# A change to a kernel

A Trainium2 kernel in raw Bass. Each change is traced through the code before it is run; then its result is given, and at the end why.

## The inputs

From the reference program:

~~~python
D_MODEL = 1024
BATCH = 1
SEQ = 512
DEPTH = 2
GRID_W = 64
CTX_LEN = 256
N_HEADS = 8
QK_NOPE = 64
QK_ROPE = 32
V_HEAD = 64
Q_LORA = 384
KV_LORA = 256
W_ATTN_IN = Q_LORA + KV_LORA + QK_ROPE
ATTN_SCALE = 1.0 / math.sqrt(QK_NOPE + QK_ROPE)
Q_BLOCK = 128
ROPE_THETA = 10000.0
FOURIER_GROUPS = 6
FOURIER_GROUP_W = 64
W_FOURIER = FOURIER_GROUPS * FOURIER_GROUP_W
SSM_GROUP_W = 16
SSM_GROUPS = 24
SSM_STATE = 64
W_SSM = SSM_GROUPS * SSM_GROUP_W
W_IN = W_ATTN_IN + W_FOURIER + W_SSM
N_BRANCH = 3
D_FF = 4 * D_MODEL
EPS = 1e-6
kernel_name = "hybrid_mla_fnet_s5_prefix_block"
~~~

The reference program's inputs, by name, type and shape:

~~~text
x: float32 [1, 512, 1024]
c: float32 [1, 1024]
ctx: float32 [1, 256, 1024]
c_ctx: float32 [1024]
ada_w: float32 [2, 1024, 6144]
ada_b: float32 [2, 6144]
ln1: float32 [2, 1024]
ln2: float32 [2, 1024]
w_in: float32 [2, 1024, 1440]
q_norm: float32 [2, 384]
w_uq: float32 [2, 384, 768]
kv_norm: float32 [2, 256]
w_ukv: float32 [2, 256, 1024]
ssm_a_re: float32 [2, 2, 24, 64]
ssm_a_im: float32 [2, 2, 24, 64]
ssm_log_step: float32 [2, 2, 24]
ssm_b_re: float32 [2, 2, 24, 64, 16]
ssm_b_im: float32 [2, 2, 24, 64, 16]
ssm_c_re: float32 [2, 2, 24, 16, 64]
ssm_c_im: float32 [2, 2, 24, 16, 64]
ssm_d: float32 [2, 384]
w_glu: float32 [2, 384, 384]
b_glu: float32 [2, 384]
w_br_attn: float32 [2, 512, 1024]
w_br_fourier: float32 [2, 384, 1024]
w_br_ssm: float32 [2, 384, 1024]
w_gate: float32 [2, 1024, 3072]
b_gate: float32 [2, 3072]
w_out: float32 [2, 1024, 1024]
w_mlp1: float32 [2, 1024, 4096]
w_mlp2: float32 [2, 4096, 1024]
final_norm: float32 [1024]
~~~

## The kernel

This version passes the check below. Parts that the changes do not touch are left out, as marked.

~~~python
from contextlib import ExitStack
import numpy as np
import concourse.bass as bass
from concourse import mybir
F32 = mybir.dt.float32
F32R = mybir.dt.float32r
ALU = mybir.AluOpType
ACT = mybir.ActivationFunctionType
AXX = mybir.AxisListType.X
P = 128
D = 1024
KD = D // P
# ... lines 13 to 18 left out
KQ, KKV = QL // P, KVL // P
SCALE = 1.0 / float(np.sqrt(NOPE + ROPE))
GROUPS, GP, NS = 24, 16, 64
CH = 8
NC = TOK // CH
NCL, NCC = LAT // CH, CTX // CH
SCAN_LOW = ((2, 2, 2, 3, 4), (18, 18, 18, 18, 18))
SCAN_EARLY = 64
SCAN_FOLD = (25, 48)
SCAN_LATE = 56
HL, HC = LAT // 2 + 1, CTX // 2 + 1
TWINS, ALONE = 62, 4
FOLDS = 3 * (TWINS + ALONE)
FOLD_ROWS = ((0, 96), (96, FOLDS))
FOLD_TWINS = (96, 3 * TWINS - 96)
FOLD_BANK = ((3, 2), (1, 2))
LINE_BANKS = (((1, 0), (1, 512), (0, 0), (0, 512)), ((0, 0), (0, 512), (2, 512), (3, 512)))
EPS = 1e-6
N_IN, N_GATES, N_BRANCH, N_OUT, QUARTERS = 12, 24, 10, 8, 4
N_PAIRS = 4
GATES, BRANCHES = N_IN, N_IN + N_GATES + N_PAIRS
OUTS = BRANCHES + N_BRANCH
MLP = OUTS + N_OUT
N_TILES = MLP + QUARTERS * 16
ENDS = (2, 5, 9)
TURN = (0, 3, 1, 2)
VALUES_PAIR = (2, 3)
def slots(l):
    before, between = 16, 5 - (l == 0)
    gates = [("gate", k) for k in range(2 - l, N_GATES)]
    return (gates[:before - 1] + [("y", i) for i in range(3)] + gates[before - 1:before - 1 + between]
            + [("glu", o) for o in range(3)] + gates[before - 1 + between:]
            + [("key", 0), ("query", 0), ("query", 1)])
RAW_SLOTS, W_SLOTS = 2, 4
ADA_TILES = 48
ADA_BLOCKS = ADA_TILES // 8
ADA_FIRST, ADA_MIXER = 2, ADA_BLOCKS
ADA_GAPS = {(0, 2): (6, 7), (1, 1): (8, 9), (1, 2): (11,)}
ADA_MLP = (10,)
ADA_SPREAD = {(0, 2): (2, 7), (1, 1): (2, 7), (1, 2): (2, 5)}
ADA_AFTER = {3: 2, 4: 3, 5: 4, 6: 5, 8: 5, 9: 7, 10: 6, 11: 8}
MLP_STEPS = 8 * len(ADA_MLP)
S5_PARTS = 6
SG = GROUPS // S5_PARTS
MLP_ADA, MLP_IN, MLP_OUT = 3, 24, 40
FIRST_STORES = {15: (("out", 0), ("out", 1)), 16: (("out", 2), ("kernel", 0), ("kernel", 1)),
                17: (("out", 3), ("out", 4), ("kernel", 2), ("kernel", 3)),
                18: (("out", 5), ("kernel", 4), ("kernel", 5))}
IN_PAIRS = ((0, 1, 2, 0, 1, 2, 0, 1, 2, 0, 1, 0), (0, 1, 2, 0, 1, 2, 0, 1, 0, 2, 3, 1))
FIRST_GATE = (1, 3)
KEY_SUMS = (3, 0)
def gate_tile(k):
    return GATES + k
def pair_tile(h2):
# ... lines 73 to 78 stand in the diff
        self.sem, self.book, self.new = sem, book, {}
        self.n, self.body, self.first = 0, None, 0
    def mark(self, key, by=1):
        self.n += by
        self.new[key] = (self.n, self.body)
        return by
    def at(self, key, turn=0):
        n, body = self.book.get(key, (1, None))
        if body is not None:
            n = turn * self.book["loop", body] + n
        return n
    def start_loop(self, name):
        self.body, self.first = name, self.n
    def end_loop(self, turns):
        k = self.n - self.first
        self.new["loop", self.body] = k
        self.n += (turns - 1) * k
        self.body = None
def build(nc, A, out, book):
    ctx = ExitStack()
    with ctx:
        BASE = 1152
        EXTRA, CONST = BASE, BASE + 15744
        RING = CONST + 8640
        HREG = RING + (RAW_SLOTS + 2 * W_SLOTS) * KD * P * 4
        REST = HREG + 2 * KD * TOK * 4
        def at(name, off, shape, dt=F32):
            return nc.alloc_sbuf_tensor_at(name, shape, dt, offset=off)
        place = [CONST]
        def const(name, shape):
            t = at(name, place[0], shape)
            n = 4
            for s in shape[1:]:
                n *= s
            place[0] += -(-n // 32) * 32
            assert place[0] <= RING
            return t
        early = const("early", [P, EARLY[-1]])
        def part(i):
            return early[:, EARLY[i]:EARLY[i + 1]]
        cvec = part(0).rearrange("p (k c) -> p k c", c=2)
        rates = part(1).rearrange("p (i g) -> p i g", g=GROUPS)
        terms = part(1).rearrange("p (a c g) -> p a c g", a=2, c=2)
        ada_b = part(2).rearrange("p (l t) -> p l t", l=DEPTH)
        ln = part(3).rearrange("p (l w k) -> p l w k", l=DEPTH, w=2)
        ident = part(4)
        ones = const("ones", [P, P])
        rope = const("rope", [P, TOK])
        ada = const("ada", [P, DEPTH, ADA_TILES, 2])
        gain = const("gain", [P, DEPTH, 2, KD, 2])
        fnorm = const("fnorm", [P, KD])
        qkn = const("qkn", [P, DEPTH, KQ + KKV])
        b_gate = const("b_gate", [P, DEPTH, 3 * KD])
# ... lines 132 to 197 left out
        root = rest("root", 6144, [P, TOK // 64])
        diag = rest("diag", 12288, [P, TOK])
# ... lines 200 to 242 left out
                    + [HREG + 4096 * j for j in (3, 4, 5, 9, 10, 11)] + [REST + 105472, REST + 109568])
        ada_first = [at(f"ada_first{j}", o, [P, D]) for j, o in enumerate(first_at)]
        ada_mixer = [at(f"ada_mixer{j}", o, [P, D]) for j, o in enumerate(
            [EXTRA + 4096 * j for j in range(3)])]
        ada_gap = [at(f"ada_gap{j}", o, [P, D]) for j, o in enumerate(
            [HREG + 6144 + 4096 * j for j in range(4)] + [HREG + 30720 + 4096 * j for j in range(4)]
            + [REST + 86016 + 4096 * j for j in range(6)] + [EXTRA, EXTRA + 4096])]
        ada_mlp = [at(f"ada_mlp{j}", EXTRA + 4096 * j, [P, D]) for j in range(2)]
        rows_first = rest("rows_first", 7168, [P, 2, 256])
        rows_mixer = at("rows_mixer", EXTRA + 12288, [P, 256])
        rows_mlp = rest("rows_mlp", W + 26496, [P, 256])
        rows_gap = at("rows_gap", EXTRA + 14336, [P, 256])
        ps = ctx.enter_context(nc.psum_tensor("ps", [P, 4, 1024], F32))
        def dram(name, shape):
            return nc.dram_tensor(name, shape, F32, kind="Internal").ap()
        bin_d = dram("bin_d", (P, GROUPS * 2 * P))
        cout_d = dram("cout_d", (DEPTH, P, GROUPS * 2 * P))
        toep_d = dram("toep_d", (DEPTH, P, GROUPS, P))
        zs_d = dram("zs_d", (DEPTH, 3, P, TOK))
        y_d = (dram("y_d0", (GROUPS, GP, CH, NC)), dram("y_d1", (GROUPS, GP, CH, NCL)))
        g_d = (dram("g_d0", (N_GATES, P, TOK)), dram("g_d1", (N_GATES, P, LAT)))
        x_d = dram("x_d", (P, KD, TOK))
        signals = []
        def signal(name):
            signals.append(Signal(ctx.enter_context(nc.semaphore(name)), book.setdefault(name, {})))
            signals[-1].name = name
            return signals[-1]
        consts_in = signal("consts_in")
        early_in = signal("early_in")
        ada_used = signal("ada_used")
        ada_row = signal("ada_row")
        ada_turned = signal("ada_turned")
        ada_ready = signal("ada_ready")
        silu_ready = signal("silu_ready")
        w_turn = signal("w_turn")
        w_split = signal("w_split")
        w_used = signal("w_used")
        ones_ready = signal("ones_ready")
        ada_full = [signal(f"ada_full{u}") for u in range(16)]
        raw_full = [signal(f"raw_full{u}") for u in range(RAW_SLOTS)]
        prep_loaded = signal("prep_loaded")
        prep_c_loaded = signal("prep_c_loaded")
        prep_act = signal("prep_act")
        prep_dve = signal("prep_dve")
        prep_pe = signal("prep_pe")
        bin_stored = signal("bin_stored")
        c_stored = [signal(f"c_stored{j}") for j in range(3)]
        v_stored = [signal(f"v_stored{j}") for j in range(2)]
        x_part = [signal(f"x_part{j}") for j in range(4)]
        x_in = signal("x_in")
        x_spilled = signal("x_spilled")
        sq_ready = signal("sq_ready")
        sq_used = signal("sq_used")
        sq_summed = signal("sq_summed")
# ... lines 297 to 302 stand in the diff
        lo_ready = signal("lo_ready")
        in_act = signal("in_act")
        in_dve = signal("in_dve")
        ropes = signal("ropes")
        sn_sq = signal("sn_sq")
        sn_hi = signal("sn_hi")
        sn_lo = signal("sn_lo")
        sn_used = signal("sn_used")
        sn_root = signal("sn_root")
        sn_scale = signal("sn_scale")
        dft_in = signal("dft_in")
        fr_a = signal("fr_a")
        fr_pq = signal("fr_pq")
        fr_b = signal("fr_b")
        fr_odd = signal("fr_odd")
        fr_evac = signal("fr_evac")
        fr_moved = signal("fr_moved")
        zs_stored = signal("zs_stored")
        us_in = signal("us_in")
        bint_in = signal("bint_in")
        cout_in = signal("cout_in")
        toep_in = signal("toep_in")
        glu_w_in = signal("glu_w_in")
        bu_done = signal("bu_done")
        bu_act = signal("bu_act")
        bu_dve = signal("bu_dve")
        scan = signal("scan")
        snat_act = signal("snat_act")
        snat_dve = signal("snat_dve")
        y_done = signal("y_done")
        y_evac = signal("y_evac")
        y_stored = [signal(f"y_stored{i}") for i in range(3)]
        y_in = [signal(f"y_in{i}") for i in range(3)]
        y_skip = signal("y_skip")
        gelu = signal("gelu")
        glu_done = signal("glu_done")
        glu_sig = signal("glu_sig")
        os_ready = signal("os_ready")
        vw_in = [signal(f"vw_in{j}") for j in range(2)]
        z_hi = signal("z_hi")
        z_lo = signal("z_lo")
        q_done = signal("q_done")
        q_hi = signal("q_hi")
        q_lo = signal("q_lo")
        k_done = signal("k_done")
        k_hi = signal("k_hi")
        k_lo = signal("k_lo")
        kr_split = signal("kr_split")
        v_done = signal("v_done")
        v_act = signal("v_act")
        sc_done = signal("sc_done")
        nmax_ready = signal("nmax_ready")
        exp_ready = signal("exp_ready")
        rsum_ready = signal("rsum_ready")
# ... lines 357 to 368 left out
        br_dve = signal("br_dve")
# ... lines 370 to 388 left out
            return ps[lo:hi, p % 4, :].rearrange("p (h c) -> p h c", h=2)[:, :, 0:n // 2]
        def halved(v, n):
            return v if n <= 512 else v.rearrange("p (h c) -> p h c", h=2)
        def product(pe, p, w, kts, xh, xl, n, first, last):
            ins = None
            for i, (kw, kx) in enumerate(kts):
                for j, (ww, xx) in enumerate(((whi, xh), (whi, xl), (wlo, xh))):
                    for h, a, b in halves_of(n):
                        ins = pe.matmul(bank(p, h, a, b), ww[:, w % W_SLOTS, kw * P:(kw + 1) * P],
                                        xx[:, kx, a:b], start=(first and i == 0 and j == 0),
                                        stop=(last and i == len(kts) - 1 and j == 2))
            return ins
        def high_step(pe, p, w, k, n):
            for ww in (whi, wlo):
                for h, a, b in halves_of(n):
                    pe.matmul(bank(p, h, a, b), ww[:, w % W_SLOTS, k * P:(k + 1) * P], hh[:, k, a:b],
                              start=(k == 0 and ww is whi), stop=False)
        def low_step(pe, p, w, k, n):
            for h, a, b in halves_of(n):
                ins = pe.matmul(bank(p, h, a, b), whi[:, w % W_SLOTS, k * P:(k + 1) * P], hl[:, k, a:b],
                                start=False, stop=(k == KD - 1))
            return ins
        def product_step(pe, p, w, k, xh, xl, n):
            return product(pe, p, w, [(k, k)], xh, xl, n, k == 0, k == KD - 1)
        def mlp_pairs(l):
            return 3 if l == 0 else 4
        def mlp_first(l):
            return 2 if l == 0 else 3
        def pt_slot(l, h2, g):
            return ((TOK if l == 0 else LAT) // 256 * h2 + g + 1) % 2
        def wait_w(pe, t):
            pe.wait_ge(w_split.sem, 2 * (t + 1))
        def norm_pair(key):
            return 1 if key == (DEPTH, 1) else 3
        def pe_sums(pe, key, n, between=()):
            p = norm_pair(key)
            pe.wait_ge(sq_used.sem, sq_used.at((key, KD - 2)))
            for b in range(n // P):
                pe.matmul(ps[:, p, 2 * b:2 * b + 2], sqa[:, b * P:b * P + P], ones[:, 0:2],
                          start=(b == 0), stop=False, skip_group_check=True)
            for u in between:
                pe_ada(pe, u)
            pe.wait_ge(sq_ready.sem, sq_ready.at((key, KD - 1)))
            for b in range(n // P):
                ins = pe.matmul(ps[:, p, 2 * b:2 * b + 2], sqt[:, (KD - 1) % 2, b * P:b * P + P], ones[:, 0:2],
                                start=False, stop=True, skip_group_check=True)
            ins.then_inc(sq_summed.sem, sq_summed.mark(key))
        def pe_norm(pe, key, n):
            steps = [8 * i + u for i in ADA_GAPS.get(key, ()) for u in range(8)]
            first, second = ADA_SPREAD.get(key, (0, 0))
            pe_sums(pe, key, n, steps[:first])
            for u in steps[first:second]:
                pe_ada(pe, u)
            pe_spread(pe, key, n)
# ... lines 443 to 449 stand in the diff
        pick = ident[:, :].rearrange("p (j s) -> p j s", s=32)[:, :, 0:2]
        def ada_home(i):
            if i < ADA_FIRST:
                o = ps[:, 2, 512 * i:512 * i + 512]
                return o[:, 0:256], rows_first[:, i], o[:, 256:272]
            if i < ADA_MIXER:
                return ps[:, 3, 768:1024], rows_mixer[:, :], ps[:, 3, 768:784]
            c = 256 + 16 * (i - ADA_MIXER)
            if i in ADA_MLP:
                return ps[:, 3, 0:256], rows_mlp[:, :], ps[:, 3, c:c + 16]
            if i in ADA_GAPS[0, 2]:
                return ((ps[:, 2, 0:256], rows_mlp[:, :], ps[:, 3, c:c + 16]) if i == ADA_GAPS[0, 2][0] else
                        (ps[:, 2, 512:768], rows_gap[:, :], ps[:, 3, c:c + 16]))
            if i in ADA_GAPS[1, 1]:
                return ((ps[:, 2, 0:256], rows_mixer[:, :], ps[:, 3, 768:784]) if i == ADA_GAPS[1, 1][0] else
                        (ps[:, 2, 512:768], rows_gap[:, :], ps[:, 3, 784:800]))
            return ps[:, 3, 512:768], rows_mixer[:, :], ps[:, 3, 768:784]
        def ada_slot(s):
            if s < 8 * ADA_FIRST:
                return ada_first[s], s // 2
            s -= 8 * ADA_FIRST
            if s < 8 * (ADA_MIXER - ADA_FIRST):
                return ada_mixer[s % 3], s % 3
            i = s // 8 + ADA_FIRST
            s %= 8
            if i in ADA_MLP:
                return ada_mlp[s % 2], s % 2
            for blocks in ADA_GAPS.values():
                if i in blocks:
                    s += 8 * blocks.index(i)
            return ada_gap[s], s
        def pe_ada(pe, s):
            i, u = divmod(s, 8)
            sums = ada_home(i)[0]
            w, slot = ada_slot(s)
            pe.wait_ge(ada_full[slot].sem, ada_full[slot].at(s | 1 if s < 8 * ADA_FIRST else s))
            for j in range(4):
                ins = pe.matmul(sums[32 * j:32 * j + 32], svec[:, u, :], w[:, 256 * j:256 * j + 256],
                                start=(u == 0), stop=(u == 7))
            ins.then_inc(ada_used.sem, ada_used.mark(s))
        def pe_turn(pe, i):
            _, rows, o = ada_home(i)
            o = o.rearrange("p (q j c) -> p q j c", q=2, c=2)
            pe.wait_ge(ada_row.sem, ada_row.at(i))
            for q in range(2):
                ins = pe.matmul(o[:, q], rows[:, q * P:(q + 1) * P], pick, start=True, stop=True, skip_group_check=True)
            ins.then_inc(ada_turned.sem, ada_turned.mark(i))
        def act_rows(act, i):
            sums, rows, _ = ada_home(i)
            act.wait_ge(ada_used.sem, ada_used.at(8 * i + 7))
            if i in ADA_AFTER:
                act.wait_ge(ada_turned.sem, ada_turned.at(ADA_AFTER[i]))
            act.copy(rows, sums).then_inc(ada_row.sem, ada_row.mark(i))
# ... lines 503 to 520 left out
        def pe_half(pe, l, h):
# ... lines 522 to 527 left out
            for j in range(2):
                for ri in range(2):
                    ins = pe.transpose(half_bank(l, h)[:, (2 * j + ri) * P:(2 * j + ri + 1) * P],
                                       s5[l].bin[c % len(s5[l].bin)][:, ri, 2 * (h % 2) + j].rearrange("p s q -> p (s q)"), ident[:, :])
# ... lines 532 to 567 left out
        def store_outputs(sp, l, c):
            u = c % len(s5[l].cz)
            sp.wait_ge(prep_dve.sem, prep_dve.at((l, "out", c)))
            sp.dma_start(cout_d[l].rearrange("p (r g s) -> p r g s", r=2, g=GROUPS)[:, :, SG * c:SG * c + SG, :],
                         s5[l].cz[u][:, :, :, 1:CH + 1, :].rearrange("p r g a b -> p r g (a b)")).then_inc(
                             c_stored[u].sem, c_stored[u].mark((l, c), 16))
        def store_kernels(sp, l, c):
            u = c % 2
            sp.wait_ge(prep_act.sem, prep_act.at((l, "v", c)))
            for j in range(SG):
                v = s5[l].vsb[32 * j:32 * j + GP, u, 0:P]
                window = bass.AP(v.tensor, v.offset, [v.ap[0], (GP, CH), (1, P)])
                sp.dma_start(toep_d[l].rearrange("(r p) g f -> p r g f", p=GP)[:, :, SG * c + j, :], window).then_inc(
# ... lines 581 to 595 left out
        def sines(act, l):
# ... lines 597 to 599 left out
            act.activation(abuf[:, 9, :], abuf[:, 7, :], ACT.Sin, scale=0.5).then_inc(
                prep_act.sem, prep_act.mark((l, "sin")))
        def pe_layer(pe, l):
            n, ncl = (TOK, NC) if l == 0 else (LAT, NCL)
            t0 = l * N_TILES
# ... lines 605 to 706 left out
            else:
                for k in range(KD):
                    first_tiles(range(2), k)
                for i in ADA_GAPS[1, 1]:
# ... lines 711 to 724 left out
                pe.wait_ge(ada_ready.sem, ada_ready.at(ADA_GAPS[1, 1][-1]))
# ... lines 726 to 771 left out
            def project(p, h2, block, xs, m, first, last):
                w = (t0 + pair_tile(h2)) % W_SLOTS
                hi, lo = (v[:, w, block * P:block * P + P] for v in (whi, wlo))
                for i, (ww, xx) in enumerate(((hi, xs[0]), (hi, xs[1]), (lo, xs[0]))):
                    for a, b in spans(m):
                        ins = pe.matmul(ps[:, p, a:b], ww, xx[:, a:b], start=(first and i == 0), stop=(last and i == 2))
# ... lines 778 to 851 left out
            def branch(seq):
# ... lines 853 to 856 left out
                if seq >= 4:
                    pe.wait_ge(br_dve.sem, br_dve.at((l, (seq - 4) // 3, (seq - 4) % 3)))
# ... lines 859 to 879 left out
            for h2 in range(4):
# ... lines 881 to 922 left out
                for u, (j, b) in enumerate(units):
# ... lines 924 to 936 left out
                    for c in kb:
                        ins = pe.transpose(ps[:, 2, c * P:c * P + P], pr[:, u % 3, c * P:c * P + P], ident[:, :])
# ... lines 939 to 960 left out
            w = t0 + OUTS
            for m in range(3):
                wait_w(pe, w + m)
            pe.wait_ge(br_dve.sem, br_dve.at((l, KD - 1, 1)))
# ... lines 965 to 978 left out
            for t in range(QUARTERS * 16):
                q, m = divmod(t, 16)
                pairs = mlp_pairs(l)
                if l == 0 and t == 2:
                    pe.wait_ge(ada_row.sem, ada_row.at(ADA_GAPS[0, 2][-1]))
                if l and t == 3:
                    pe.wait_ge(ada_ready.sem, ada_ready.at(ADA_GAPS[1, 2][0]))
# ... lines 986 to 992 left out
                if t == early - 1:
# ... lines 994 to 1002 left out
                    if l:
                        pe_turn(pe, ADA_GAPS[1, 2][0])
# ... lines 1005 to 1015 left out
                if l == 0:
                    step = t - MLP_ADA
                    if 0 <= step <= MLP_STEPS and step % 8 == 0:
                        for i in ADA_MLP[step // 8 - 1:step // 8] if step else ADA_GAPS[0, 2]:
# ... lines 1020 to 1031 left out
                pe.wait_ge(prep_act.sem, prep_act.at((1, "v", S5_PARTS - 1)))
            pe_norm(pe, (l + 1, 1), n)
        block = ctx.enter_context(nc.Block())
        @block.tensor
        def _(pe):
            pe.wait_ge(ones_ready.sem, ones_ready.at(1))
            pe.wait_ge(silu_ready.sem, silu_ready.at(0))
            for s in range(4):
                pe_ada(pe, s)
            pe_sums(pe, (0, 1), TOK)
            pe_ada(pe, 4)
            pe_ada(pe, 5)
            pe_spread(pe, (0, 1), TOK)
            pe_ada(pe, 6)
            pe_ada(pe, 7)
            pe_turn(pe, 0)
            for l in range(DEPTH):
                pe_layer(pe, l)
        w_main = A["w_main"]
        n_all = DEPTH * N_TILES
        @block.sync
        def _(sp):
            def load_ada(step):
                w, slot = ada_slot(step)
                sp.dma_start(w[:], A["ada_w"][step]).then_inc(ada_full[slot].sem, ada_full[slot].mark(step, 16))
            def load_w(t):
                if t >= RAW_SLOTS:
                    sp.wait_ge(w_split.sem, 2 * (t - RAW_SLOTS + 1))
                sp.dma_start(raw[:, t % RAW_SLOTS, :], w_main[t]).then_inc(raw_full[t % RAW_SLOTS].sem, 16)
            for j in range(4):
                sp.dma_start(x[:, 2 * j:2 * j + 2, :], A["x_t"][:, 2 * j:2 * j + 2, :]).then_inc(
                    x_part[j].sem, x_part[j].mark(0, 16))
            for step in range(KD // 2):
                load_ada(step)
            load_w(0)
            for step in range(KD // 2, KD):
                load_ada(step)
            load_w(1)
            for step in range(KD, 2 * KD):
                load_ada(step)
            for t in range(2, n_all):
                load_w(t)
                for what, c in FIRST_STORES.get(t, ()):
                    (store_outputs if what == "out" else store_kernels)(sp, 0, c)
                late = t - (MLP + MLP_OUT + 6)
                if 0 <= late < 2 * S5_PARTS and late % 2 == 0:
                    store_outputs(sp, 1, late // 2)
                    store_kernels(sp, 1, late // 2)
                if t == BRANCHES + RAW_SLOTS - 1:
                    for u in range(3):
                        sp.wait_ge(g_stored[u].sem, g_stored[u].at((0, N_GATES - 3 + u)))
                    sp.wait_ge(w_used.sem, w_used.at(gate_tile(N_GATES - 1)))
                    for step in range(8 * ADA_FIRST, 8 * ADA_MIXER):
                        if step >= 8 * ADA_FIRST + 3:
# ... lines 1086 to 1092 stand in the diff
                    else:
                        sp.wait_ge(br_dve.sem, br_dve.at((key[0], KD - 1, 2)))
                    if key == (1, 1):
                        for j in range(2):
                            sp.wait_ge(c_stored[j].sem, c_stored[j].at((1, S5_PARTS - 2 + j)))
                            sp.wait_ge(v_stored[j].sem, v_stored[j].at((1, S5_PARTS - 2 + j)))
                    for i in ADA_GAPS[key]:
                        for u in range(8):
                            load_ada(8 * i + u)
                step = t - (MLP + MLP_ADA + 2)
                if t < N_TILES and 0 <= step < MLP_STEPS:
                    if step < 2:
                        sp.wait_ge(ada_used.sem, ada_used.at(8 * ADA_GAPS[0, 2][-1] + 6 + step))
                    else:
                        sp.wait_ge(ada_used.sem, ada_used.at(8 * ADA_MLP[(step - 2) // 8] + (step - 2) % 8))
                    load_ada(8 * ADA_MLP[step // 8] + step % 8)
        @block.gpsimd
        def _(pool):
            def split(t0, u, i):
                pool.wait_ge(raw_full[u % 2].sem, i * 32 + 16 * (u // 2 + 1))
                if t0:
                    pool.wait_ge(w_used.sem, i * 4 + (u - 3))
                pool.sem_inc(w_turn.sem, 1)
                pool.tensor_scalar(whi[:, u, :], raw[:, u % 2, :], 1.0, 0.0, ALU.mult, ALU.add).then_inc(
                    w_split.sem, 1)
                pool.wait_ge(w_split.sem, i * 8 + (2 * u + 1))
                pool.tensor_tensor(wlo[:, u, :], raw[:, u % 2, :], whi[:, u, :].bitcast(F32), ALU.subtract).then_inc(
                    w_split.sem, 1)
            for u in range(W_SLOTS):
                split(False, u, 0)
            with pool.Fori(1, n_all // W_SLOTS) as i:
                for u in range(W_SLOTS):
                    split(True, u, i)
        def act_square(act, key, n, k):
            l, w = key
            if w == 2:
                act.wait_ge(x_add.sem, x_add.at((l, k)))
            elif l:
                act.wait_ge(x_add.sem, x_add.at((l - 1, "mlp", QUARTERS - 1, k)))
            elif k % 2 == 0:
                act.wait_ge(x_part[k // 2].sem, x_part[k // 2].at(0))
            if k >= 2:
                act.wait_ge(sq_used.sem, sq_used.at((key, max(k - 2, 1))))
            act.activation(sqt[:, k % 2, 0:n], x[:, k, 0:n], ACT.Square).then_inc(
                sq_ready.sem, sq_ready.mark((key, k)))
        def act_squares(act, key, n):
            for k in range(KD):
                act_square(act, key, n, k)
        def act_root(act, key, n):
            act.wait_ge(sq_summed.sem, sq_summed.at(key))
            act.activation(root[:, 0:n // 64], ps[:, norm_pair(key), 0:n // 64], ACT.Sqrt, bias=eps_col[:, 0:1],
                           scale=1.0 / D).then_inc(rms_ready.sem, rms_ready.mark(key))
        def act_norm(act, l, w, n):
# ... lines 1146 to 1151 stand in the diff
                act_hi(act, l, w, n, k)
            if (l, w) == (1, 1):
                act.wait_ge(bin_stored.sem, bin_stored.at(S5_PARTS - 1))
            if (l, w) in ADA_GAPS:
                for i in ADA_GAPS[l, w]:
                    act_rows(act, i)
        def act_hi(act, l, w, n, k):
            at_ = ada_tile(0 if w == 1 else 3, k)
            act.wait_ge(nt_ready.sem, nt_ready.at((l, w, k)))
            for s, (a, b) in enumerate(spans(n)):
                ins = act.activation(hh[:, k, a:b], nt[:, k % 2, a:b], ACT.Identity, bias=ada[:, l, at_, s:s + 1])
            ins.then_inc(hi_ready.sem, hi_ready.mark((l, w, k)))
        def act_layer(act, l):
            n, ncl = (TOK, NC) if l == 0 else (LAT, NCL)
            if l == 0:
                for k in range(KD // 2):
                    act_hi(act, 0, 1, TOK, k)
                act_rows(act, 1)
                for k in range(KD // 2, KD):
                    act_hi(act, 0, 1, TOK, k)
                for dst, name in ((b_gate, "b_gate"), (qkn, "qkn"), (b_glu, "b_glu"), (ssm_d, "ssm_d"),
                                  (fnorm, "fnorm"), (rope, "rope")):
                    act.dma_start(dst[:], A[name]).then_inc(consts_in.sem, consts_in.mark(0, 16))
                load_c(act, 0)
            else:
                act_norm(act, l, 1, TOK)
            act.wait_ge(lo_ready.sem, lo_ready.at((l, 1, KD - 1)))
            if l == 1:
                act.wait_ge(ada_turned.sem, ada_turned.at(ADA_GAPS[1, 1][-1]))
                act.dma_start(x_d, x[:, :, :]).then_inc(x_spilled.sem, x_spilled.mark(l, 16))
                act.wait_ge(x_spilled.sem, x_spilled.at(l))
                for j in range(2):
                    act.wait_ge(c_stored[j].sem, c_stored[j].at((1, S5_PARTS - 2 + j)))
                    act.wait_ge(v_stored[j].sem, v_stored[j].at((1, S5_PARTS - 2 + j)))
                act.dma_start(bint[:].rearrange("p g r s -> p (g r s)"), bin_d).then_inc(
                    bint_in.sem, bint_in.mark(l, 16))
            def evacuate(i, dst, p):
                act.wait_ge(w_used.sem, w_used.at(l * N_TILES + i))
                m = TOK if i < 6 else n
                act.copy(halved(dst[:, 0:m], m), pair(p, m)).then_inc(in_act.sem, in_act.mark((l, i)))
            def square(j):
                src, m = (zkv[:, j], TOK) if j < KKV else (zq[:, j - KKV], n)
                act.activation(sq_s[:, j, 0:m], src[:, 0:m], ACT.Square).then_inc(sn_sq.sem, sn_sq.mark((l, j)))
            def square_high(j):
                src, m = (zkv[:, j], TOK) if j < KKV else (zq[:, j - KKV], n)
                act.activation(sq_hi[j][:, 0:m], src[:, 0:m], ACT.Square).then_inc(sn_hi.sem, sn_hi.mark((l, j)))
            def act_halves(c):
                act_half(act, 0, 2 * c)
                act_half(act, 0, 2 * c + 1)
            def store_inputs():
                act.wait_ge(in_dve.sem, in_dve.at((l, 2)))
                act.dma_start(zs_d[l].rearrange("i p f -> p i f"), zs[:].rearrange("p i s c -> p i (s c)")).then_inc(
                    zs_stored.sem, zs_stored.mark(l, 16))
# ... lines 1205 to 1209 left out
            def key_root():
                act.wait_ge(sn_used.sem, sn_used.at((l, 1)))
                act.activation(rs_s[:, :], ps[:, KEY_SUMS[l], 0:TOK], ACT.Sqrt, bias=eps_col[:, 0:1],
                               scale=1.0 / (KKV * P)).then_inc(sn_root.sem, sn_root.mark((l, 1)))
            def shared_key():
                act.wait_ge(w_used.sem, w_used.at(l * N_TILES + 5))
# ... lines 1216 to 1289 left out
            def gate(k, p):
                m, j = divmod(k, 3)
                act.wait_ge(w_used.sem, w_used.at(l * N_TILES + gate_tile(k)))
# ... lines 1293 to 1295 left out
                act.activation(halved(gt[:, k % 3, 0:n], n), pair(p, n), ACT.Tanh, bias=b_gate[:, l, b * KD + m:b * KD + m + 1],
                               scale=0.5).then_inc(g_ready.sem, g_ready.mark((l, k)))
# ... lines 1298 to 1313 left out
            act.activation(rs_q[:, 0:n], ps[:, 2, 0:n], ACT.Sqrt, bias=eps_col[:, 0:1], scale=1.0 / (KQ * P)).then_inc(
# ... lines 1315 to 1424 left out
            for h2 in range(4):
# ... lines 1426 to 1430 left out
                def exponent(u):
# ... lines 1432 to 1435 left out
                    act.activation(pr[:, u % 3, a:TOK], ps[:, u % 2, a:TOK], ACT.Exp,
                                                      bias=nmx[:, u % 4:u % 4 + 1], scale=1.0,
# ... lines 1438 to 1488 left out
            base = l * N_TILES + MLP
# ... lines 1490 to 1503 left out
                        load_ab(act, 1)
                        load_c(act, 1)
                    if t == KD:
                        exponents(act, 1)
                    step = t - MLP_ADA
                    if 0 <= step < MLP_STEPS and step % 8 == 7:
                        act_rows(act, ADA_MLP[step // 8])
                    if MLP_IN <= t < MLP_IN + 2 * S5_PARTS:
                        act_half(act, 1, t - MLP_IN)
                    if MLP_OUT <= t < MLP_OUT + 2 * S5_PARTS and (t - MLP_OUT) % 2 == 0:
                        act_kernels(act, 1, (t - MLP_OUT) // 2)
            act.wait_ge(msq_ready.sem, msq_ready.at((l, QUARTERS - 1, KD - 1)))
            act.wait_ge(midh_ready.sem, midh_ready.at((l, QUARTERS - 1, KD - 1)))
        def load_ab(act, l):
            act.dma_start(s5[l].abuf[:, 0:3, :], A["ssm_a"][l]).then_inc(prep_loaded.sem, prep_loaded.mark((l, "a"), 16))
            act.dma_start(s5[l].b_in[:], A["ssm_b"][l]).then_inc(prep_loaded.sem, prep_loaded.mark(l, 16))
        def load_c(act, l):
            act.dma_start(s5[l].c_in[:], A["ssm_c"][l]).then_inc(prep_c_loaded.sem, prep_c_loaded.mark(l, 16))
        @block.scalar
        def _(act):
            act.dma_start(early[:], A["early"]).then_inc(early_in.sem, early_in.mark(0, 16))
            act.dma_start(s5[0].b_in[:], A["ssm_b"][0]).then_inc(prep_loaded.sem, prep_loaded.mark(0, 16))
            act.wait_ge(ones_ready.sem, ones_ready.at(1))
            act.activation(sm[:, 0:1], eps_col[:, 0:1], ACT.Silu).then_inc(silu_ready.sem, silu_ready.mark("table"))
            act.wait_ge(early_in.sem, early_in.at(0))
            act.activation(svec[:, :, 0:2], cvec, ACT.Silu).then_inc(silu_ready.sem, silu_ready.mark(0))
            step_sizes(act, 0)
            act_square(act, (0, 1), TOK, 0)
            act_square(act, (0, 1), TOK, 1)
            magnitudes(act, 0)
            act_square(act, (0, 1), TOK, 2)
            act_square(act, (0, 1), TOK, 3)
            sines(act, 0)
            act_square(act, (0, 1), TOK, 4)
            act_square(act, (0, 1), TOK, 5)
            act_square(act, (0, 1), TOK, 6)
            act_square(act, (0, 1), TOK, 7)
            act_root(act, (0, 1), TOK)
            act_rows(act, 0)
            for l in range(DEPTH):
                act_layer(act, l)
            act_squares(act, (DEPTH, 1), LAT)
            act_root(act, (DEPTH, 1), LAT)
            for k in range(KD):
                act.wait_ge(fin_ready.sem, fin_ready.at(k))
                act.dma_start(out[:, k, :], xo[:, k, :]).then_inc(out_stored.sem, out_stored.mark(k, 16))
            act.wait_ge(out_stored.sem, out_stored.at(KD - 1))
        def add_squares(dve, key, k, n):
            dve.wait_ge(sq_ready.sem, sq_ready.at((key, k)))
            if k > 1:
                dve.wait_ge(sq_used.sem, sq_used.at((key, k - 1)))
            if k:
                dve.tensor_tensor(sqa[:, 0:n], sqt[:, 0, 0:n] if k == 1 else sqa[:, 0:n], sqt[:, k % 2, 0:n],
                                  ALU.add).then_inc(sq_used.sem, sq_used.mark((key, k)))
# ... lines 1558 to 1563 stand in the diff
                              root[:, 0:n // 64:2].unsqueeze(2).to_broadcast(shape), ALU.mult).then_inc(
                                  diag_ready.sem, diag_ready.mark(key))
        def dve_norm(dve, l, w, n, first=0, last=KD):
            def lo(k):
                dve.wait_ge(hi_ready.sem, hi_ready.at((l, w, k)))
                at_ = ada_tile(0 if w == 1 else 3, k)
                for s, (a, b) in enumerate(spans(n)):
                    ins = dve.scalar_tensor_tensor(hl[:, k, a:b], nt[:, k % 2, a:b], ada[:, l, at_, s:s + 1],
                                                   hh[:, k, a:b].bitcast(F32), ALU.add, ALU.subtract)
                ins.then_inc(lo_ready.sem, lo_ready.mark((l, w, k)))
            dve.wait_ge(rstd_spread.sem, rstd_spread.at((l, w)))
            for k in range(first, last):
                if k >= 2:
                    dve.wait_ge(lo_ready.sem, lo_ready.at((l, w, k - 2)))
                for s, (a, b) in enumerate(spans(n)):
                    ins = dve.scalar_tensor_tensor(nt[:, k % 2, a:b], x[:, k, a:b], gain[:, l, w - 1, k, s:s + 1],
                                                   ps[:, norm_pair((l, w)), a:b], ALU.mult, ALU.mult)
                ins.then_inc(nt_ready.sem, nt_ready.mark((l, w, k)))
                if k > first:
                    lo(k - 1)
            lo(last - 1)
        def rotate(dve, src, part, second, n, key):
            dve.tensor_tensor(part[64:96, 0:n], src[64:96, 0:n], rope[64:96, 0:n], ALU.mult).then_inc(
                ropes.sem, ropes.mark((*key, 0)))
            dve.tensor_tensor(second[64:96, 0:n], src[96:128, 0:n], rope[96:128, 0:n], ALU.mult).then_inc(
                ropes.sem, ropes.mark((*key, 1)))
            dve.wait_ge(ropes.sem, ropes.at((*key, 1)))
            dve.tensor_tensor(part[64:96, 0:n], second[64:96, 0:n], part[64:96, 0:n], ALU.add).then_inc(
                ropes.sem, ropes.mark((*key, 2)))
        def dve_layer(dve, l):
            n, ncl = (TOK, NC) if l == 0 else (LAT, NCL)
            order = slots(l)
            def inputs(i):
                dve.wait_ge(w_used.sem, w_used.at(l * N_TILES + i))
                dve.tensor_copy(zs[:, i, :, :].rearrange("p s (h c) -> p s h c", h=2),
                                pair(i, TOK).rearrange("p h (c s) -> p s h c", s=CH)).then_inc(
                    in_dve.sem, in_dve.mark((l, i)))
            if l == 0:
                dve_norm(dve, 0, 1, TOK, 0, KD // 2)
                doubled(dve, 0, 4)
                dve_ada(dve, 1)
                dve_gain(dve, 0, 0, KD // 2, KD)
                dve_norm(dve, 0, 1, TOK, KD // 2, KD)
                inputs(0)
                inputs(1)
                inverses(dve, 0)
                input_weights(dve, 0)
                table_rows(dve, 0)
                input_tables(dve, 0, 0)
                inputs(2)
                for c in range(1, S5_PARTS):
                    input_tables(dve, 0, c)
                dve.wait_ge(consts_in.sem, consts_in.at(0))
                dve.tensor_scalar(b_gate[:], b_gate[:], 0.5, None, ALU.mult).then_inc(
# ... lines 1618 to 1623 left out
            else:
                invert(dve, (l, 1), TOK)
                dve_norm(dve, l, 1, TOK)
                dve.wait_ge(ada_turned.sem, ada_turned.at(ADA_GAPS[1, 1][-1]))
                for i in ADA_GAPS[1, 1]:
# ... lines 1629 to 1637 left out
            def scale(q, src, rs, kts, m):
                if q == 0:
                    dve.tensor_scalar(qkn[:, l, 0:KQ], qkn[:, l, 0:KQ], SCALE, None, ALU.mult).then_inc(
                        rstd_ready.sem, rstd_ready.mark((l, "gain")))
                    dve.wait_ge(rstd_ready.sem, rstd_ready.at((l, "gain")))
                dve.wait_ge(sn_root.sem, sn_root.at((l, q)))
                dve.reciprocal(rs[:, 0:m], rs[:, 0:m]).then_inc(rstd_ready.sem, rstd_ready.mark((l, "s", q)))
                dve.wait_ge(rstd_ready.sem, rstd_ready.at((l, "s", q)))
# ... lines 1646 to 1665 left out
            def steps_apart(first, last):
                for c in range(first, last):
# ... lines 1668 to 1676 left out
            def steps(first, last):
                if l:
                    steps_apart(first, last)
                    return
                for c in range(first, last):
# ... lines 1682 to 1716 left out
            scale(1, zkv, rs_s, KKV, TOK)
            scale(0, zq, rs_q, KQ, n)
# ... lines 1719 to 1772 left out
            def rotate_query(h2, j, p):
                if j:
                    dve.wait_ge(w_used.sem, w_used.at(l * N_TILES + pair_tile(h2)))
# ... lines 1776 to 1846 left out
            def branch_ready(m, j):
                b = 10 * m + ENDS[j]
                if b % 8 == 7:
                    dve.wait_ge(w_used.sem, w_used.at(l * N_TILES + BRANCHES + b // 8))
                else:
                    dve.wait_ge(br_done.sem, br_done.at((l, m, j)))
            for m in range(KD):
                dve.wait_ge(gl_in[m % 2].sem, gl_in[m % 2].at((l, m)))
                for j in range(3):
# ... lines 1856 to 1860 left out
                    dve.scalar_tensor_tensor(halved((acc, tmp, tmp)[j][:, 0:n], n), halved(gl[m % 2][:, j, 0:n], n), 1.0,
                                             pair(3 * m + j, n), ALU.add, ALU.mult).then_inc(
                                                 br_dve.sem, br_dve.mark((l, m, j)))
                    if j == 1:
                        dve.wait_ge(br_dve.sem, br_dve.at((l, m, 1)))
# ... lines 1866 to 1869 left out
                    if j == 2:
                        dve.wait_ge(br_dve.sem, br_dve.at((l, m, 2)))
# ... lines 1872 to 1882 left out
            for m in range(KD):
                if m == KD - 1:
                    add_squares(dve, (l, 2), m - 1, n)
                dve.wait_ge(w_used.sem, w_used.at(l * N_TILES + OUTS + m))
# ... lines 1887 to 1892 left out
            if l:
                dve_ada(dve, ADA_GAPS[1, 2][0])
            base = l * N_TILES + MLP
            for t in range(QUARTERS * 16):
# ... lines 1897 to 1915 left out
                if l == 0:
# ... lines 1917 to 1925 left out
                    if t == MLP_ADA + MLP_STEPS + 2:
                        for i in (*ADA_GAPS[0, 2], *ADA_MLP):
# ... lines 1928 to 1936 left out
        def tt(dve, o, a, b, op, key=None):
# ... lines 1938 to 1943 left out
        def stt(dve, o, a, c, b, op1, op2, key=None):
# ... lines 1945 to 2153 left out
        np.eye(P, dtype=np.float32))], 1))
# ... lines 2155 to 2189 left out
~~~

## The check

Each version is built for the chip and then run in the instruction-level simulator with its race detector on. The run must end, and the outputs must be finite and agree with the reference within bounds. A version can fail by a data race, a semaphore race, a deadlock, NaN or inf, wrong values, a read of memory that it has not written, or a refusal by the build. The simulator fills memory that was never written with NaN and refuses most reads of bytes that still belong to an earlier tile. The race detector takes semaphore waits and drains, with what follows from them, as order. Queue order serves between TensorE's matmuls and transposes, except in the row-tile case below; on another engine it does not order a compute instruction's write after an earlier compute instruction's read, whatever the distance. It also counts as data races, when nothing orders them, two engines on one PSUM bank and 32-partition quadrant, reads included; two matmuls from different row tiles of one tiling mode into one bank and quadrant; and two Pool instructions in which different Q7 cores both read or both write the same 16 partitions, the cores being counted from each operand's start partition. A wait on an engine's compute instruction covers its earlier compute instructions. Most reads of SBUF or PSUM bytes last written under another tensor's name are refused, padding included.

## Change 1, to the kernel above

~~~diff
--- before.py
+++ after.py
@@ -73,6 +73,7 @@
     return GATES + N_GATES + h2
 def ada_tile(row, k):
     return (k // 4) * 8 + 4 * row + k % 4 if row < 2 else row * KD + k
+ACT_DIAGONAL = (1, 2)
 EARLY = tuple(np.cumsum([0, 2 * KD, 4 * GROUPS, DEPTH * ADA_TILES, DEPTH * 2 * KD, P]).tolist())
 class Signal:
     def __init__(self, sem, book):
@@ -297,6 +298,7 @@
         rms_ready = signal("rms_ready")
         rstd_ready = signal("rstd_ready")
         diag_ready = signal("diag_ready")
+        diag_scaled = signal("diag_scaled")
         rstd_spread = signal("rstd_spread")
         nt_ready = signal("nt_ready")
         hi_ready = signal("hi_ready")
@@ -443,7 +445,10 @@
             for u in steps[second:]:
                 pe_ada(pe, u)
         def pe_spread(pe, key, n):
-            pe.wait_ge(diag_ready.sem, diag_ready.at(key))
+            if key == ACT_DIAGONAL:
+                pe.wait_ge(diag_scaled.sem, diag_scaled.at(key))
+            else:
+                pe.wait_ge(diag_ready.sem, diag_ready.at(key))
             for a, b in spans(n):
                 ins = pe.matmul(ps[:, norm_pair(key), a:b], ones[:, :], diag[:, a:b], start=True, stop=True)
             ins.then_inc(rstd_spread.sem, rstd_spread.mark(key))
@@ -1086,7 +1091,13 @@
                             sp.wait_ge(ada_used.sem, ada_used.at(step - 3))
                         load_ada(step)
                 ahead = t - W_SLOTS - RAW_SLOTS
-                if ahead in (OUTS, N_TILES - 8, N_TILES + OUTS):
+                last = ahead - (N_TILES + OUTS)
+                if 0 <= last < 4:
+                    if last == 0:
+                        sp.wait_ge(br_dve.sem, br_dve.at((1, KD - 1, 2)))
+                    for u in range(2 * last, 2 * last + 2):
+                        load_ada(8 * ADA_GAPS[1, 2][0] + u)
+                if ahead in (OUTS, N_TILES - 8):
                     key = (1, 1) if ahead == N_TILES - 8 else (ahead // N_TILES, 2)
                     if key == (1, 1):
                         sp.wait_ge(w_used.sem, w_used.at(N_TILES - 9))
@@ -1146,6 +1157,11 @@
             if l or w == 2:
                 act_squares(act, (l, w), n)
                 act_root(act, (l, w), n)
+            if (l, w) == ACT_DIAGONAL:
+                act.wait_ge(rstd_ready.sem, rstd_ready.at((l, w)))
+                for b in range(n // P):
+                    ins = act.activation(diag[:, b * P:b * P + P], ident[:, :], ACT.Copy, scale=root[:, 2 * b:2 * b + 1])
+                ins.then_inc(diag_scaled.sem, diag_scaled.mark((l, w)))
             for k in range(KD):
                 if k == 2 and (l, w) in ADA_GAPS:
                     act.wait_ge(ada_used.sem, ada_used.at(8 * ADA_GAPS[l, w][0] + 7))
@@ -1558,6 +1574,8 @@
         def invert(dve, key, n):
             dve.wait_ge(rms_ready.sem, rms_ready.at(key))
             dve.reciprocal(root[:, 0:n // 64], root[:, 0:n // 64]).then_inc(rstd_ready.sem, rstd_ready.mark(key))
+            if key == ACT_DIAGONAL:
+                return
             dve.wait_ge(rstd_ready.sem, rstd_ready.at(key))
             shape = [P, n // P, P]
             dve.tensor_tensor(diag[:, 0:n].rearrange("p (b t) -> p b t", t=P), ident[:, :].unsqueeze(1).to_broadcast(shape),
~~~

### Trace

1. The diff, in order.
 - Hunk 1: adds the constant `ACT_DIAGONAL = (1, 2)`.
 - Hunk 2: adds the semaphore `diag_scaled`.
 - Hunk 3: `pe_spread` waits on `diag_scaled` for key (1, 2), and on `diag_ready` otherwise.
 - Hunk 4: SP spreads the eight loads of ada block 11 over four trips, `last` = 0..3, two each. Buffers `ada_gap[0..7]`, semaphores `ada_full[0..7]`.
 - Hunk 5: ACT waits on `rstd_ready`, then writes `diag` from `ident` scaled by `root` columns 0, 2, 4, 6, and increments `diag_scaled`.
 - Hunk 6: DVE's `invert` returns after the reciprocal for key (1, 2).

2. Bookkeeping. `diag_scaled.mark((l, w))` runs once and adds 1, so `at(key)` is 1. A key absent from the book defaults to 1 through `book.get(key, (1, None))`, so the building pass has a value. `diag_ready` now has no mark for (1, 2). Its only printed waiter, `pe_spread`, skips that key, and key (2, 1) is renumbered with its mark. The name `last` in the SP body collides with nothing printed there. Counts agree.

3. Operands of the new activation. For l = 1, w = 2 the width is n = LAT = 512, so b runs 0..3. Trip 0 writes `diag[:, 0:128]` with `root[:, 0:1]`; trip 2 writes 256:384 with `root[:, 4:5]`; trip 3 writes 384:512 with `root[:, 6:7]`. `root` has 12 columns, and `act_root` plus the reciprocal fill 0..7. The sums put block b in PSUM columns 2b and 2b+1, so column 2b is right, and the removed path's `0:n // 64:2` picks the same ones. The scale is an fp32 `[P, 1]` SBUF operand; the Trainium skill (ScalarE: Activation LUTs) allows scale as a per-partition pointer and lists copy in every table set. Each element is 0·r or 1·r, exact, with bias zero. Values match the old diagonal.

4. Does ACT read `root` after the reciprocal? ACT writes `root` in `act_root` and increments `rms_ready`. DVE waits on it, inverts in place and increments `rstd_ready`. ACT waits on `rstd_ready.at((1, 2))`. All printed increments of that semaphore are on DVE, whose queue is in order, and the wait is for its cumulative count. The read is ordered.

5. May ACT overwrite the `diag` bytes? The older reader is the spread matmul of key (1, 1). DVE waited on its `rstd_spread` in `dve_norm`, and ACT's wait on the reciprocal inherits that. Bytes of that region used under other names are covered likewise: whatever DVE knew before its former write, it knew before the reciprocal except its own rstd wait, and ACT now waits on exactly that instruction. ACT's own earlier accesses return through `rms_ready` to DVE and back, so ACT queue order is not relied upon.

6. Does the spread matmul see all of `diag`? Only the fourth activation increments, and a wait on an engine's compute instruction covers its earlier compute instructions. PE reads columns 0:512, all written under `diag`. The output is `ps[:, 3, 0:512]`, the bank where `act_root` read the sums. `diag_scaled` comes from ACT after that read, so PE's write is ordered behind it. No other engine is printed on that bank at that point.

7. Later users of `root` and `diag`. `act_root` for (2, 1) overwrites `root` after ACT's scale reads. ACT first waits on `sq_summed` from PE, and PE had waited on `diag_scaled`; that covers the reads. DVE's `diag` write for (2, 1) follows its wait on `rstd_spread.at((1, 2))`, which follows ACT's writes and PE's read. DVE's dropped wait on `rstd_ready` protected only its own read of `root`, and that read went away with it.

8. Can the handshake form a cycle? PE: `pe_sums` with steps 0 and 1 between, steps 2 to 4, spread, then steps 5 to 7. ACT: squares, root, wait for the reciprocal, diagonal, hi 0 and 1, and only at k = 2 the wait on `ada_used` for step 95. DVE: wait on `rms_ready`, reciprocal, then `dve_norm` waiting on the spread. Nothing before ACT's diagonal needs the spread. The chain runs PE, ACT, DVE, ACT, PE, DVE without closing.

9. SP trips. With t = ahead + 6, trip 0 has ahead = N_TILES + OUTS, waits on `br_dve.at((1, KD - 1, 2))`, and loads steps 88, 89; trip 1: 90, 91; trip 2: 92, 93; trip 3: 94, 95. The largest t, N_TILES + OUTS + 9, is below N_TILES + MLP + 64. All eight are issued once. The old branch for ahead = OUTS and N_TILES - 8 keeps keys (0, 2) and (1, 1), with their waits.

10. Could the delayed loads starve PE? `load_w(t)` waits for splits through tile t - 2, whose split needs tile t - 6 = ahead used. Thus steps 94, 95 wait at most for output tile 3 of layer 1, while PE asks for them in `pe_norm` of (1, 2), whose squares need x updated from all eight output tiles. The call's line is left out, but the `x_add` waits in `act_square` place it after those products. PE never holds tile 3 waiting for step 94.

11. Memory of the delayed loads. `ada_gap[0..3]` starts at HREG + 6144 and `[4..7]` at HREG + 30720; with 3072-byte rows these are the k ≥ 2 rows of the two halves. Trips 1 to 3 follow trip 0's `br_dve` wait on the same sequencer, so earlier users stay excluded. The next writers, hi at k = 2 and lo behind it, wait for `ada_used` of step 95. Could another writer now slip between trips 0 and 3? Loading was already permitted from output tile 0 and the data had to survive until `pe_norm`, so such a writer would have destroyed it before; none is printed.

12. Per-slot semaphores. Slot s gets one load of block 11, in the old order per slot. The preceding load on it was awaited by PE in the (1, 1) ada steps; later `w_used`, then `w_split`, carry that to SP. No load of block 11 shares an `ada_full` in flight with another load, the hazard the Trainium skill (DMA: Bandwidth & Descriptors) warns of.

13. Weighing. No fault was found. The riskiest new access is ACT's write of `diag`, closed by `act.wait_ge(rstd_ready.sem, rstd_ready.at((l, w)))`, with PE's read closed by the `diag_scaled` wait. Left-out call sites and region neighbours carry the remaining doubt. A pass is expected.

Verdict before the run: it passes the check (chance of passing: 88 in 100).

### Result

The version passed the check. It also gave the right result on a Trainium2 chip.

## Why change 1 passed

A near version deadlocked:

~~~text
DeadlockException: Deadlock detected!
simulate(): machine quiescent with 54 timeline(s) still parked — deadlock:
  core 0 I-12754: parked on SemWait { wait: SyncWait { sync_type: semaphore, id: 108, ant_name: Some("w_split"), wait_mode: sem_ge_imm, wait_value: Some(10), wait_reg: None }, receive_overhead_ns: 0 }
  core 0 I-13478: parked on SemWait { wait: SyncWait { sync_type: semaphore, id: 109, ant_name: Some("w_used"), wait_mode: sem_ge_reg, wait_value: None, wait_reg: Some("Pool_tmp_13475") }, receive_overhead_ns: 8 }
[cut]
~~~

From that version to this one:

~~~diff
--- before.py
+++ after.py
@@ -299,4 +299,5 @@
         rstd_ready = signal("rstd_ready")
         diag_ready = signal("diag_ready")
+        diag_scaled = signal("diag_scaled")
         rstd_spread = signal("rstd_spread")
         nt_ready = signal("nt_ready")
@@ -445,5 +446,8 @@
                 pe_ada(pe, u)
         def pe_spread(pe, key, n):
-            pe.wait_ge(diag_ready.sem, diag_ready.at(key))
+            if key == ACT_DIAGONAL:
+                pe.wait_ge(diag_scaled.sem, diag_scaled.at(key))
+            else:
+                pe.wait_ge(diag_ready.sem, diag_ready.at(key))
             for a, b in spans(n):
                 ins = pe.matmul(ps[:, norm_pair(key), a:b], ones[:, :], diag[:, a:b], start=True, stop=True)
@@ -1157,6 +1161,6 @@
                 act.wait_ge(rstd_ready.sem, rstd_ready.at((l, w)))
                 for b in range(n // P):
-                    ins = act.activation(diag[:, b * P:b * P + P], ident[:, :], ACT.Identity, scale=root[:, 2 * b:2 * b + 1])
-                ins.then_inc(diag_ready.sem, diag_ready.mark((l, w)))
+                    ins = act.activation(diag[:, b * P:b * P + P], ident[:, :], ACT.Copy, scale=root[:, 2 * b:2 * b + 1])
+                ins.then_inc(diag_scaled.sem, diag_scaled.mark((l, w)))
             for k in range(KD):
                 if k == 2 and (l, w) in ADA_GAPS:
~~~

The change could most easily break in the numbering of the semaphore that tells PE the diagonal is ready. `mark` numbers increments in the order in which the code is written out, and the scalar block is built before the DVE's. ACT therefore needs its own counter. `signal("diag_scaled")` provides it: one increment on ACT, so `pe_spread` waits for 1 on key (1, 2), and `diag_ready` keeps DVE's increments alone.

The near version marked (1, 2) on `diag_ready` from ACT. That increment took number 1, so DVE's mark for (0, 1) took number 2. At run time the first diagonal raises the semaphore only to 1. PE waits for 2 at the very first `pe_spread`, and ACT's increment lies far behind that point.

The message fits a stop this early. `w_split` at 10 needs a fifth tile to be split, while Pool's first four give 8. Pool is parked on `w_used` at a register value, likely 1 in its first loop turn. PE's own parked wait is likely in the cut part. The rule comes from the code of `mark` and the build order. The `ACT.Identity` to `ACT.Copy` edit does not explain a deadlock; its separate effect was not run.

The trace in hindsight. The forecast was right. The deciding step is 2, with 8 beside it: `diag_scaled` is marked once, `at(key)` is 1, and `diag_ready` loses its (1, 2) mark. Step 2 did not say why a separate counter is needed, namely that ACT's marks are numbered before DVE's, and step 13 ranked the `diag` write first instead. Recounted: 12 columns in `root`, steps 88 to 95, t up to N_TILES + OUTS + 9, tile t - 6, and offsets 6144 and 30720 as third rows of the two halves all hold. Steps 5, 6, 10 and 11 rested partly on left-out lines about earlier users of `diag`, the bank, the norm call and other writers. The pass settles them for the checker, and the chip run gave the right result.

To carry over. When an increment moves to another engine in a kernel that numbers increments as the code is written out, compare the order in which the engine blocks are built with the run-time order. Check that the moved increment has a semaphore of its own and that its waiter names that one.
